# A change to a kernel

A Trainium2 kernel in raw Bass. Each change is traced through the code before it is run; then its result is given, and at the end why.

## The inputs

From the reference program:

~~~python
D_MODEL = 1024
BATCH = 1
SEQ = 512
DEPTH = 2
HEAD_DIM = 64
ROPE_THETA = 10000.0
BLOCK = 128
NORM_EPS = 1e-6
NEG_INF = -1e30
DA_HEADS = D_MODEL // (2 * HEAD_DIM)
DA_QK = DA_HEADS * 2 * HEAD_DIM
DA_V = DA_HEADS * 2 * HEAD_DIM
WINDOW = 128
SW_HEADS = D_MODEL // HEAD_DIM
SW_KV_HEADS = 4
SW_GROUP = SW_HEADS // SW_KV_HEADS
FFN_HIDDEN = ((8 * D_MODEL // 3 + 255) // 256) * 256
N_A = DEPTH // 2
N_B = DEPTH - N_A
GRID_W = 64
CTX_LEN = 256
A_WIDTH = 512
B_WIDTH = 512
A_CONV = 3
B_CONV = 31
AB_IN = 3 * A_WIDTH + 2 * B_WIDTH
AB_OUT = A_WIDTH + B_WIDTH
N_HEADS = 16
N_KV_HEADS = 4
Q_GROUP = N_HEADS // N_KV_HEADS
Q_W = N_HEADS * HEAD_DIM
KV_W = N_KV_HEADS * HEAD_DIM
D_FF = 2816
FFN_CONV = 3
EPS = 1e-6
NEG_INF_2 = -1e30
N_EVEN = (DEPTH + 1) // 2
N_ODD = DEPTH // 2
_drawn_inputs = setup_inputs
def setup_inputs(seed=0):
    out = dict(first_inputs(seed))
    for name, value in second_inputs(seed + 1).items():
        if name != "x":
            out[name + "_2"] = value
    return out
def setup_inputs(seed=0):
    import zlib
    import numpy as np
    out = dict(_drawn_inputs(seed))
    spreads = {}
    factors = {'ffn_norm': 3.273,
     'da_q_norm': 3.487,
     'da_k_norm': 3.353,
     'da_lambda': 3.36,
     'da_subln': 3.102,
     'kv_norm': 8.0,
     'k_norm': 8.0,
     'sw_q_norm': 8.0,
     'sw_sinks': 30.795,
     'ctx_2': 12.54,
     'norm_mix_2': 8.0,
     'norm_ffn_2': 64.0,
     'conv_b_bias_2': 200.0,
     'ln_b_gain_2': 200.0,
     'ln_b_bias_2': 200.0,
     'sinks_2': 8.0,
     'final_norm_2': 24.229,
     'c_ctx_2': 3.214,
     'conv_b_2': 6.582,
     'w_qkv_2': 2.681,
     'w_o_2': 2.706}
    for name, (base, spread) in spreads.items():
        noise = np.random.default_rng([zlib.crc32(name.encode()), seed]).standard_normal(out[name].shape)
        drawn = base * np.exp(spread * noise) if base else spread * noise
        out[name] = __import__('jax').numpy.asarray(drawn.astype(out[name].dtype))
    for name, factor in factors.items():
        out[name] = (out[name] * factor).astype(out[name].dtype)
    return out
~~~

## The kernel

This version passes the check below. Parts that the changes do not touch are left out, as marked.

~~~python
import math
import numpy as np
import concourse.bass as bass
from concourse import mybir
from contextlib import ExitStack
F32 = mybir.dt.float32
F32R = mybir.dt.float32r
BF16 = mybir.dt.bfloat16
I32 = mybir.dt.int32
ALU = mybir.AluOpType
ACT = mybir.ActivationFunctionType
AX = mybir.AxisListType.X
# ... lines 13 to 17 left out
ALL = SEQ + CTX
# ... lines 19 to 28 left out
SUM_TILE = 1
# ... lines 30 to 44 left out
def make_plan():
# ... lines 46 to 48 left out
    def add(kind, blocks, **kw):
        st = dict(kind=kind, nb=blocks, loads0=list(loads), **{key + "0": v for key, v in n.items()}, **kw)
        n["block"] += blocks
        if kind == "heads":
# ... lines 53 to 55 left out
        elif kind in ("kv", "q"):
# ... lines 57 to 62 left out
        n["tile"] += {"ffn": blocks // 2, "cffn": blocks // 2, "mix_b": blocks}.get(kind, 0)
        n["gate"] += {"ffn": blocks // 2, "cffn": blocks // 2, "mix_a": blocks // 2, "mix_c": blocks // 2}.get(kind, 0)
        n["conv"] += blocks if kind == "cffn" else 0
        if kind == "resid":
            st.setdefault("feed", None)
            st["feed0"] = 8 * n["hset"]
        if kw.get("squares"):
            st["sq0"] = 8 * n["rms"]
        if stages[-1]["kind"] == "norm" and stages[-1].get("late"):
            st["late"] = stages[-1]
        stages.append(st)
    def norm(**kw):
        stages.append(dict(kind="norm", lin0=n["lin"], norm0=n["norm"], hset0=n["hset"], rms0=n["rms"], ht0=n["ht"], **kw))
        n["norm"] += 0 if kw.get("late") else 1
        n["ht"] += 0 if kw.get("late") else 1
        n["rms"] += 1
        n["hset"] += 0 if kw.get("final") else 1
    def ffn(up_kind, layer, toks, tag, next_toks, gates=None, feed=None):
        t0 = tile = 0
        last_tile, loads = [None] * 4, [0] * 4
        def mod_of(groups, per):
# ... lines 84 to 86 left out
            m = dict(layer=layer, n0=tile, per=per, count=min(per * groups, 48 - tile), before=list(last_tile),
# ... lines 88 to 102 left out
    add("heads", 8, w="da_qkv")
    add("resid", KT_D, k=KT_D, toks=SEQ, w="da_wo", src="O", gates=None, squares=SEQ, ready=7)
# ... lines 105 to 107 left out
    add("kv", 2, w="sw_kv", tag="a", ctx=False, wgain="kv_norm")
    add("q", 4, w="sw_q", tag="a", ctx=False, wgain="attn_norm1")
# ... lines 110 to 116 left out
    layernorm = dict(kind="layernorm", lin0=n["lin"], tile0=n["tile"])
    stages.append(layernorm)
    n["tile"] += 4
    add("resid", KT_D, k=KT_D, toks=ALL, w="w_out", src="A", gates=(0, 16), squares=ALL, ready=4)
    layernorm["after"] = stages[-1]
# ... lines 122 to 124 left out
    add("kv", 2, w="g_kv", tag="b", ctx=True)
    add("q", 4, w="g_q", tag="b", ctx=True)
# ... lines 127 to 130 left out
    for st, after in zip(stages, stages[1:]):
        if st["kind"] == "norm" and after["kind"] == "kv" and not st.get("late"):
            st["kv"] = after
    ring = [st for st in stages if "nb" in st]
    for st, after in zip(ring, ring[1:] + [None]):
        st["after"] = after
# ... lines 137 to 142 stand in the diff
        e = math.floor(math.log2(rest))
        q = math.floor(rest / 2.0 ** (e - 9)) * 2.0 ** (e - 9)
        parts.append(q)
        rest -= q
    return parts + [rest]
def program(nc, dram, out):
    stages = make_plan()
    stack = ExitStack()
    with stack:
# ... lines 152 to 229 left out
        psum = stack.enter_context(nc.psum_tensor("psum", [P, 8 * 512], F32))
# ... lines 231 to 233 left out
        def ps_of(st, s, a=0, b=ALL):
# ... lines 235 to 241 left out
        s_mm = sem("block_multiplied")
        s_ev = sem("psum_evacuated")
# ... lines 244 to 277 left out
        names = ("pj", "trq", "sc", "tra", "av", "otr",
                 "pje", "qte", "ex", "ate", "osq", "ohi",
                 "rms", "rope", "mx", "comb", "osb", "osc", "olo",
                 "pr", "por", "whi", "wlo")
        s_da = {k: sem(f"da_{k}") for k in names}
        sw_names = ("kpj", "ktr", "pj", "trq", "sc", "tre", "av", "spr",
                    "kpe", "khi", "pje", "rot", "qhi", "ex", "ete", "invb", "ohi", "sinke",
                    "krms", "krope", "klo", "rms", "rope", "qlo", "mx", "sinkx", "inv", "vzero", "invw", "osb", "olo", "kpr", "pr", "whi")
        only_a = ("krms", "kpr", "rms", "pr")
        s_swt = {t: {k: sem(f"sw{t}_{k}") for k in sw_names if t == "a" or k not in only_a}
                 for t in ("a", "b")}
        def tap_sum(c):
# ... lines 290 to 295 stand in the diff
        LOADS_MOD = [sum(-(-(st["mod"]["count"] - u) // st["mod"]["per"]) for st in stages
                         if st.get("mod") and st["mod"]["layer"] == 0 and u < st["mod"]["per"]) for u in range(4)]
        MOD_TILES = 48
# ... lines 299 to 308 left out
        def gain_of(st, kt, c):
            if isinstance(st["gain"], tuple):
# ... lines 311 to 316 left out
        def key_tiles(st, t):
            loc = [t - 1, t, t + 1] if st["ctx"] else [t - 1, t]
            return [j for j in loc if 0 <= j < 4] + ([4, 5] if st["ctx"] else [])
# ... lines 320 to 322 left out
        def span(st, p, x):
            n = P * len(key_tiles(st, p // 2 % 4))
            if st["ctx"]:
# ... lines 326 to 329 left out
        def out_bank(st, m):
            return 5 if st["ctx"] else 4 + m % 2
        def e_slot(st, p, x):
            wide = 5 * P if st["ctx"] else 2 * P
            return wide * (2 * (p % 2) + x)
# ... lines 335 to 349 left out
        def turn_bank(st, what, n):
            return 6 + turn_order(st).index((what, n)) % 2
        def turn_before(st, what, n):
            at = turn_order(st).index((what, n))
# ... lines 354 to 359 left out
        def kv_buf(st, a, b):
            return (work if st["ctx"] else kv_tmp)[:, a:b]
        def slot_of(st, b):
            if st["kind"] == "heads":
                return 3 * D, 0, 3 * D * (b % 2), 0
            if st["kind"] in ("kv", "q"):
                return 2 * D, 2 * D * (b % 2), 3 * D * (b % 2), 2 * (b % 2)
            return st["k"] * P, D * (b % 4), D * (b % 4), b % 4
        def loads_of(st, b, grp=None):
            per = {"heads": 1, "kv": 2, "q": 2}.get(st["kind"], 4)
            idx = slot_of(st, b)[3]
            return st["loads0"][idx] + (b // per if grp is None else grp) + 1
        block = stack.enter_context(nc.Block())
        @block.sync
        def _(sp):
# ... lines 375 to 387 left out
            def load_mod(m, g, slot):
                before = m["before"][slot] if isinstance(g, int) and g == 0 else m["n0"] + m["per"] * (g - 1) + slot
                if before is not None:
                    sp.wait_ge(s_modd, before + (MOD_TILES * m["layer"] + 1))
                sp.dma_start(mod_w[slot], dram["w_mod"][m["per"] * g + (MOD_TILES * m["layer"] + m["n0"] + slot), :, :])\
                  .then_inc(s_modl[slot], 16)
            def load(st, b, bi, wait, ncol_src=None):
                n, raw, _, idx = slot_of(st, b)
                if not (isinstance(wait, int) and wait <= 0):
                    sp.wait_ge(s_lo, wait)
                sp.dma_start(w_raw[:, raw:raw + n], dram[st["w"]][bi, :, :]).then_inc(s_loaded[idx], 16)
            for st in stages:
# ... lines 400 to 402 left out
                prev = st["before"]
                if st["kind"] == "heads":
                    def load_part(bi, part):
                        cols = slice(D * part, D * (part + 1))
                        sp.dma_start(w_raw[:, cols], dram[st["w"]][bi, :, cols]).then_inc(s_loaded[part], 16)
# ... lines 408 to 416 left out
                    sp.dma_start(X[:, :, SEQ:ALL], dram["ctx"]).then_inc(s_ctx, 16)
                elif st["kind"] in ("kv", "q"):
                    for b in range(nb):
                        same = prev["kind"] in ("kv", "q")
                        load(st, b, b, b0 + b - 1 if same or b >= 2 else b0)
                else:
                    linear = prev is not None and prev["kind"] not in ("heads", "kv", "q")
                    m = st.get("mod")
# ... lines 425 to 451 left out
        def _(pool):
            pool.wait_ge(s_const, 1)
            def root(a, b, ready, value, done):
                pool.wait_ge(ready, value)
                pool.tensor_tensor(tok_r[:, a:b], tok_ms[:, a:b], half[:, a:b], ALU.pow).then_inc(done, 1)
            def root_of_sum(a, b, ready, value, done):
                pool.wait_ge(ready, value)
# ... lines 459 to 532 left out
            for st in stages:
                if st["kind"] == "norm":
                    root(0, st["toks"] // P, s_ms, st["rms0"] + 1, s_pw)
                elif st["kind"] == "mix_a":
# ... lines 537 to 542 left out
                elif st["kind"] == "layernorm":
                    root(0, 6, s_ln["ms"], 1, s_ln["pw"])
                elif st["kind"] == "heads":
# ... lines 546 to 560 left out
                elif st.get("w") == "fup0_2":
# ... lines 562 to 564 left out
                    pool.memset(sw_va, 0.0).then_inc(s_swt["a"]["vzero"], 1)
                elif st["kind"] == "kv" and st["tag"] == "a":
                    for t in range(4):
                        root(8 + 4 * (t % 2), 12 + 4 * (t % 2), s_swt["a"]["krms"], t + 1, s_swt["a"]["kpr"])
                elif st["kind"] == "kv":
                    pool.wait_ge(s_mm, st["block0"])
                    pool.memset(sw_va, 0.0)
                    pool.memset(sw_vb[:], 0.0).then_inc(s_swt["b"]["vzero"], 1)
                elif st["kind"] == "q":
                    S = s_swt[st["tag"]]
# ... lines 575 to 579 left out
                    for m in range(-2, 17):
                        if m >= 1:
                            widen(m - 1)
                        if m < 14 and not st["ctx"]:
                            root(q_root(m + 2), q_root(m + 2) + 4, S["rms"], m + 3, S["pr"])
        @block.scalar
        def _(act):
# ... lines 587 to 618 left out
                act.activation(masks_b[:], masks[:], ACT.Copy).then_inc(s_constb, 1)
            def split(st, b, bi, grp=None):
                n, raw, off, idx = slot_of(st, b)
# ... lines 622 to 629 stand in the diff
                if st.get("wgain"):
                    for k in range(KT_D):
                        r = act.activation(w_hi[:, off + 256 * k:off + 256 * (k + 1)], w_raw[:, raw + 256 * k:raw + 256 * (k + 1)],
                                           ACT.Copy, scale=vcol(st["wgain"], k))
                else:
                    r = act.activation(w_hi[:, off:off + n], w_raw[:, raw:raw + n], ACT.Copy)
                r.then_inc(s_hi, 1)
                act.drain()
            def linear(st, evac):
                nb = st["nb"]
                m = st.get("mod")
                if m and m["n0"] == 0:
                    act.wait_ge(s_cl, 16 * (m["layer"] + 1))
                    act.activation(mod_c[:], mod_c[:], ACT.Silu).then_inc(s_cact, 1)
                    act.drain()
# ... lines 645 to 652 stand in the diff
                            ahead(s, i)
# ... lines 654 to 660 stand in the diff
                    if s < 1:
                        ahead(s, g)
                    elif st["after"] is not None:
                        nxt = st["after"]
                        if nxt["kind"] in ("heads", "kv", "q"):
                            if s == 2:
                                split(nxt, 0, 0)
                        else:
                            split(nxt, s - 1, s - 1)
# ... lines 670 to 717 left out
            def tap_products(first, last):
                u = padded(SUM_TILE)
                for j in range(first, min(last, TAPS)):
# ... lines 721 to 745 left out
            def evac_mix_c(st):
                def f(b, s, i):
# ... lines 748 to 754 left out
                    if b >= 2 * SUM_TILE + 2:
                        first = 3 * (b - 2 * SUM_TILE - 2)
                        tap_products(first, first + 3)
# ... lines 758 to 772 left out
            def norm(st):
                if st.get("kv"):
                    split(st["kv"], 1, 1)
                for kt in range(KT_D):
                    act.wait_ge(s_ht, 8 * st["ht0"] + kt + 1)
                    for a, b, c in segs(st["toks"]):
                        dst = (hc_hi if c else hx_hi)[:, kt, :]
                        if isinstance(st["gain"], tuple):
# ... lines 781 to 785 left out
            def heads(st):
                S = s_da
                def evac_proj(n, t, par, first=False):
                    bank = t if first else t % 2
                    root = tok_r[:, t:t + 1]
                    act.wait_ge(S["pj"], n + 1)
                    if first and t == 0:
                        act.wait_ge(s_pw, 1)
                    act.activation(da_qk[:, t, :], pb[:, bank, 0:256], ACT.Copy, scale=root)
                    if not (isinstance(n, int) and n < 2):
# ... lines 796 to 798 left out
                    if t == 0 and not (isinstance(n, int) and n < 8):
                        act.wait_ge(S["av"], n - 4)
                    act.activation(da_v[:, par, t, :], pb[:, bank, 256:384], ACT.Copy, scale=root).then_inc(S["pje"], 1)
# ... lines 802 to 805 left out
                def weights(j, i):
                    act.wait_ge(S["tra"], j + 1)
                    if not (isinstance(j, int) and j < 2):
# ... lines 809 to 827 left out
                def slot(h, par, i, first=False, more=True, new=True):
                    j = 4 * h + i
                    for c in range(2):
                        u = 2 * i + c
                        act.wait_ge(S["mx"], 8 * h + (u + 1))
                        act.activation(work[:, 1024 * (i % 2) + 512 * c:1024 * (i % 2) + 512 * c + (i + 1) * P],
                                       pb[:, 2 + c, 0:(i + 1) * P], ACT.Exp, bias=neg_max[:, u:u + 1],
                                       accum_out=row_sum[:, u:u + 1]).then_inc(S["ex"], 1)
                    if not (first and i == 0):
                        weights(j - 1, (i - 1) % 4)
                    if i == 1 and not first:
                        output_squares(h - 1)
                    if i == 3 and not first:
                        outputs_high(h - 1)
                    if new:
                        for part in (FIRST_REFILL if first else REFILL)[i]:
# ... lines 844 to 848 left out
                    elif more:
                        turned(j + 3, i - 1, 1 - par)
                evac_proj(0, 0, 0, first=True)
                evac_proj(1, 1, 0, first=True)
                constants()
                evac_proj(2, 2, 0, first=True)
                evac_proj(3, 3, 0, first=True)
                for t in range(3):
                    turned(t, t, 0)
                for i in range(4):
                    slot(0, 0, i, first=True)
# ... lines 860 to 865 left out
                for i in range(4):
                    slot(6, 0, i, new=False)
                    if i in (1, 2):
# ... lines 869 to 874 stand in the diff
            def keys_turned(st, t):
                S = s_swt[st["tag"]]
                act.wait_ge(S["ktr"], t + 1)
# ... lines 878 to 880 left out
            def kv(st):
                S = s_swt[st["tag"]]
                nt = 6 if st["ctx"] else 4
                def root(t):
                    return tok_r[:, t:t + 1] if st.get("late") else 1.0
                if st.get("late"):
                    split(st, 1, 1)
                    act.wait_ge(s_pw, st["late"]["rms0"] + 1)
                for n in range(2 * nt):
                    t = n % nt
                    if n == 2:
                        split(st["after"], 0, 0)
# ... lines 893 to 914 left out
            def swa(st):
                S = s_swt[st["tag"]]
                def evac_proj(m):
# ... lines 918 to 920 left out
                    root = 1.0 if st["ctx"] else tok_r[:, m % 4:m % 4 + 1]
                    r = act.activation(sw_raw[:, m % 2, :], pb[:, 0, 0:256], ACT.Copy, scale=root)
                    if not st["ctx"]:
                        r = act.activation(sw_sq[:, m % 2, SEQ:ALL], pb[:, 0, 0:256], ACT.Square, scale=root)
                    r.then_inc(S["pje"], 1)
# ... lines 926 to 930 left out
                def exps(p, x):
                    hh = HALF_HEADS[p % 2][x]
                    col = 4 * (p // 2 % 4) + hh
                    act.wait_ge(S["mx"], 2 * p + x + 1 if st["ctx"] else p + 1)
                    w0, w1 = span(st, p, x)
                    e = e_slot(st, p, x)
                    root = 1.0 if st["ctx"] else tok_r[:, q_root(p // 2) + hh:q_root(p // 2) + hh + 1]
                    r = act.activation(work[:, e:e + (w1 - w0)], psum[:, w0:w1], ACT.Exp, bias=neg_max[:, col:col + 1],
                                       scale=root, accum_out=row_sum[:, col:col + 1])
                    if st["ctx"] or x == 1:
                        r.then_inc(S["ex"], 1)
# ... lines 942 to 967 left out
                def refill(b, part):
# ... lines 969 to 972 left out
                    if st.get("wgain"):
# ... lines 974 to 982 left out
                keys_turned(st["before"], (6 if st["ctx"] else 4) - 1)
                evac_proj(1)
                turned(0)
                split(st, 1, 1)
                turned(1)
                for p in range(34):
# ... lines 989 to 1006 left out
                    if half and m < 14:
                        turned(m + 2)
                    if half and m:
# ... lines 1010 to 1017 stand in the diff
                    if not st.get("final") and not st.get("late"):
                        norm(st)
                elif k == "heads":
                    heads(st)
                elif k == "kv":
                    kv(st)
                elif k == "q":
                    swa(st)
                elif k == "layernorm":
# ... lines 1027 to 1031 left out
        def _(dve):
# ... lines 1033 to 1106 left out
            def split(st, b, bi, grp=None):
                n, raw, off, idx = slot_of(st, b)
                dve.wait_ge(s_hi, st["block0"] + bi + 1)
                if st.get("wgain"):
                    for k in range(KT_D):
                        r = low_weights(st, off, raw, k)
                else:
                    r = dve.tensor_tensor(w_lo[:, off:off + n], w_raw[:, raw:raw + n], w_hi[:, off:off + n].bitcast(F32),
                                          ALU.subtract)
                r.then_inc(s_lo, 1)
                dve.drain()
# ... lines 1118 to 1121 left out
            def linear(st, evac):
                nb = st["nb"]
                m = st.get("mod")
                if m:
                    dve.wait_ge(s_cact, m["layer"] + 1)
                def mod(s, i):
                    if not m or s >= m["per"] or (isinstance(i, int) and m["per"] * i + s >= m["count"]):
# ... lines 1129 to 1133 left out
                                                     accum_out=mods[:, m["layer"], c, bass.ds(m["per"] * i + (m["n0"] + s), 1)])
                    r.then_inc(s_modd, 1)
                    dve.drain()
# ... lines 1137 to 1144 stand in the diff
                            ahead(s, i)
                            evac(4 * i + s, s, i)
# ... lines 1147 to 1153 stand in the diff
                for s in range(4):
                    if s < 1:
                        ahead(s, g)
                    elif st["after"] is not None:
                        nxt = st["after"]
                        if nxt["kind"] in ("heads", "kv", "q"):
                            if s == 2:
                                split(nxt, 0, 0)
                        else:
                            split(nxt, s - 1, s - 1)
                    evac(4 * g + s, s, g)
                    mod(s, g)
            def evac_resid(st):
# ... lines 1167 to 1172 left out
                def f(b, s, i):
                    dve.wait_ge(s_mm, b + (st["block0"] + 1))
                    for a, e, c in segs(toks):
                        if st["gates"] is None:
# ... lines 1177 to 1185 left out
                    elif st["squares"]:
# ... lines 1187 to 1208 left out
            def low_part(q, src, toks, value, tile=None, hi=a_hi, lo=a_lo):
                dve.wait_ge(s_ahi, value)
                t = q if tile is None else tile
# ... lines 1212 to 1227 left out
            def neighbours(dst, src, prev, nxt, toks, last=None):
# ... lines 1229 to 1234 left out
                if last is not None:
# ... lines 1236 to 1252 left out
            def conv_taps(first, last):
# ... lines 1254 to 1256 left out
                for tap in range(first, last):
# ... lines 1258 to 1262 left out
                    elif j < 30:
# ... lines 1264 to 1341 left out
            def norm(st):
# ... lines 1343 to 1347 left out
                if st.get("kv"):
                    split(st["kv"], 1, 1)
                dve.wait_ge(s_rb, st["norm0"] + 1)
                if st.get("final"):
# ... lines 1352 to 1356 left out
                mod = isinstance(st["gain"], tuple)
# ... lines 1358 to 1384 left out
            def rotate(x, t1, t2, tc, ts, done=None):
# ... lines 1386 to 1391 left out
                if done is not None:
                    r.then_inc(done, 1)
                dve.drain()
            def heads(st):
                S = s_da
                def rope(n, t):
                    t1, t2 = work[:, 2560:2816], work[:, 2816:3072]
                    x = da_qk[:, t, :]
                    dve.wait_ge(S["pje"], n + 1)
# ... lines 1401 to 1409 left out
                def combine(h, par, i):
                    e0 = work[:, 1024 * (i % 2):1024 * (i % 2) + (i + 1) * P]
                    e1 = work[:, 1024 * (i % 2) + 512:1024 * (i % 2) + 512 + (i + 1) * P]
                    dve.wait_ge(S["ex"], 8 * h + (2 * i + 2))
# ... lines 1414 to 1429 left out
                def outputs_low(h):
                    dve.wait_ge(S["ohi"], h + 1)
                    dve.scalar_tensor_tensor(o_lo[:, h, :], pb[:, 6, :], sub_gain[:, 0:1], o_hi[:, h, :].bitcast(F32),
                                             ALU.mult, ALU.subtract).then_inc(S["olo"], 1)
# ... lines 1434 to 1444 left out
                def slot(h, par, i, first=False, more=True, new=True):
# ... lines 1446 to 1452 left out
                    if i == 1 and not first:
# ... lines 1454 to 1456 left out
                    elif more:
                        rope(j + 3, i - 1)
                    if i == 2 and not first:
                        output_norm(h - 1)
                    if i == 3 and not first:
                        outputs_low(h - 1)
                    combine(h, par, i)
                    if new:
                        for part in (FIRST_REFILL if first else REFILL)[i]:
# ... lines 1466 to 1476 left out
                for i in range(4):
                    slot(0, 0, i, first=True)
# ... lines 1479 to 1484 left out
                for i in range(4):
                    slot(6, 0, i, new=False)
                    if i in (1, 2):
# ... lines 1488 to 1493 stand in the diff
            def kv(st):
                S = s_swt[st["tag"]]
                nt = 6 if st["ctx"] else 4
                k_tab = kv_tmp[:, 2560:3072]
                if st.get("late"):
                    split(st, 1, 1)
# ... lines 1500 to 1506 left out
                for t in range(nt):
# ... lines 1508 to 1510 left out
                    if not st["ctx"]:
                        mean_squares(kv_buf(st, 1024 + 256 * (t % 2), 1280 + 256 * (t % 2)).rearrange("p (n f) -> p n f", n=4),
                                     8 + 4 * (t % 2), 4, HD, S["krms"])
                    if t < 4:
                        if st["ctx"]:
# ... lines 1516 to 1522 left out
                    if not st["ctx"]:
# ... lines 1524 to 1527 left out
                    elif t < 4:
# ... lines 1529 to 1533 left out
                    if t == 1:
                        split(st["after"], 0, 0)
# ... lines 1536 to 1543 left out
            def swa(st):
                S = s_swt[st["tag"]]
                t1, t2 = sw_t[:, 0, :], sw_t[:, 1, :]
                sinks = neg_sink[:, 1 if st["ctx"] else 0, :]
                def rotated(m):
                    x, t = sw_raw[:, m % 2, :], m % 4
                    dve.wait_ge(S["pje"], m + 1)
                    if st["ctx"]:
                        rotate(x, t1, t2, over(axial[:, 2, t, :], 4), over(axial[:, 3, t, :], 4), S["rot"])
                    else:
                        if m >= 4:
                            dve.wait_ge(S["ex"], 2 * m - 6)
# ... lines 1556 to 1569 left out
                def maxima(p):
# ... lines 1571 to 1573 left out
                    if st["ctx"]:
# ... lines 1575 to 1604 left out
                def inverses(m):
                    if m:
                        dve.wait_ge(S["invw"], m)
                    dve.wait_ge(S["ex"], 4 * m + 4 if st["ctx"] else 2 * m + 2)
# ... lines 1609 to 1617 left out
                def low_outs(m):
# ... lines 1619 to 1621 left out
                    dve.tensor_tensor(o_lo[dst], sw_osb[:].rearrange("p (a n) -> p a n", a=2),
                                      o_hi[dst].bitcast(F32), ALU.subtract).then_inc(S["olo"], 1)
                    dve.drain()
                def refill(b, part):
# ... lines 1626 to 1631 left out
                    if st.get("wgain"):
# ... lines 1633 to 1644 left out
                split(st, 1, 1)
                for p in range(35):
# ... lines 1647 to 1655 left out
                    if half == 0 and 0 < m < 15 and not st["ctx"]:
# ... lines 1657 to 1660 left out
                    if half and m < 16:
                        sink_args(m)
                    if half and m < 14 and st["ctx"]:
# ... lines 1664 to 1671 stand in the diff
                    if st.get("gain") == (0, 0):
                        modulation()
                    norm(st)
                elif k == "heads":
                    heads(st)
                elif k == "kv":
                    kv(st)
                elif k == "q":
                    swa(st)
                elif k == "layernorm":
# ... lines 1682 to 1686 left out
        def _(pe):
            def three(dst, wh, wl, xh, xl, first, last, group=False):
                pe.matmul(dst, wh, xh, start=first, stop=False)
# ... lines 1690 to 1699 left out
            def norm(st):
                wide = st["toks"] == ALL
                pe.wait_ge(s_ev, st["lin0"] + 1)
                keep_busy(0, 20 if wide else 14)
# ... lines 1704 to 1706 left out
                if not st.get("final"):
                    keep_busy(2, 18 if wide else 12)
# ... lines 1709 to 1717 left out
            def layernorm(st):
                pair(st["after"], 0, 4)
# ... lines 1720 to 1738 left out
            def start(st, b):
                pe.wait_ge(s_lo, b + (st["block0"] + 1))
                pe.wait_ge(s_ev, b + (st["lin0"] + 1))
            def operand(st, k):
                if st["src"] == "H":
                    pe.wait_ge(s_h, 8 * (hset[0] - 1) + k + 1)
                elif st["src"] in ("A", "B"):
# ... lines 1746 to 1753 stand in the diff
                for a, e, c in segs(st["toks"]):
                    if st["src"] == "H":
                        xh, xl = (hc_hi[:, k, :], hc_lo[:, k, :]) if c else (hx_hi[:, k, :], hx_lo[:, k, :])
                    elif st["src"] == "A":
                        xh, xl = a_hi[:, k, a:e], a_lo[:, k, a:e]
                    else:
                        xh, xl = o_hi[:, k, :], o_lo[:, k, :]
                    r = three(ps_of(st, s, a, e), wh, wl, xh, xl, k == 0, k == st["k"] - 1)
                if k == st["k"] - 1:
                    r.then_inc(s_mm, 1)
            def pair(st, k0, k1):
                if k0 == 0:
                    start(st, 0)
                    start(st, 1)
                for k in range(k0, k1):
# ... lines 1769 to 1780 stand in the diff
                            start(st, 4 * i + s)
                            for k in range(st["k"]):
                                step(st, s, k)
            def heads(st):
                S = s_da
                def project(n, t, par, h):
                    if t == 0:
                        pe.wait_ge(s_lo, h + (st["block0"] + 1))
                    if not (isinstance(n, int) and n < 6):
                        pe.wait_ge(S["pje"], n - 1)
# ... lines 1791 to 1798 left out
                def turn_qk(n, t):
                    pe.wait_ge(S["rope"], n + 1)
                    if not (isinstance(n, int) and n < 1):
# ... lines 1802 to 1805 left out
                def scores(h, par, i, first):
# ... lines 1807 to 1809 left out
                    for c in range(2):
                        u = 2 * i + c
                        if not (first and i == 0):
                            pe.wait_ge(S["ex"], 8 * h + (u - 1))
# ... lines 1814 to 1820 left out
                def turn(j, i):
                    pe.wait_ge(S["comb"], j + 1)
                    if not (isinstance(j, int) and j < 2):
# ... lines 1824 to 1840 left out
                def slot(h, par, i, first=False, more=True):
                    j = 4 * h + i
                    scores(h, par, i, first)
                    if not more:
                        pair(st["after"], *((0, 1), (2, 3), (4, 5), (5, 6))[i])
                    if not (first and i == 0):
                        turn(j - 1, (i - 1) % 4)
                    if not more and i < 2:
                        pair(st["after"], 2 * i + 1, 2 * i + 2)
                    if i == 3 and not first:
                        pe.wait_ge(S["qte"], j + 3 if more else 32)
                        turn_outputs(h - 1)
                    if more and not (first and i < 2):
                        project(j + 4, i, 1 - par, h + 1)
                    if not (first and i == 0):
                        if i == 1 and not first:
                            pe.wait_ge(S["osb"], h)
                        values(j - 1, par if i else 1 - par, (i - 1) % 4)
                    if i == 3 and not first and more:
                        pe.wait_ge(S["olo"], h)
                    if i == 0:
                        turn_qk(j + 3, 3)
                    elif more:
# ... lines 1864 to 1881 left out
                pe.wait_ge(S["pje"], 1)
# ... lines 1883 to 1885 left out
                pe.wait_ge(S["pje"], 2)
# ... lines 1887 to 1889 left out
                pe.wait_ge(S["pje"], 4)
                pe.wait_ge(s_constb, 1)
                for i in range(4):
                    slot(0, 0, i, first=True)
# ... lines 1894 to 1901 left out
                pe.wait_ge(S["pje"], 32)
                for i in range(4):
                    slot(7, 1, i, more=False)
                turn(31, 3)
# ... lines 1906 to 1912 stand in the diff
                    xh, xl = h_tile(k, t)
                    r = pe.matmul(dst, xh, w_hi[:, off:off + 256], start=k == 0, stop=False)
                    if k == 0 and mark is not None:
# ... lines 1916 to 1919 left out
            def turn_keys(st, t):
                S = s_swt[st["tag"]]
# ... lines 1922 to 1928 left out
            def kv(st):
                S = s_swt[st["tag"]]
                nt = 6 if st["ctx"] else 4
                pe.wait_ge(s_lo, st["block0"] + 1)
                for k in range(KT_D):
                    pe.wait_ge(s_h, 8 * (hset[0] - 1) + k + 1)
                    w = slice(256 * k, 256 * (k + 1))
                    for t in range(nt):
                        if k == 0:
                            pe.wait_ge(s_ev, st["lin0"] + 1 + (t // 2 if st["ctx"] else t))
# ... lines 1939 to 1945 left out
                    if k == 3 and st.get("late"):
# ... lines 1947 to 1953 left out
            def swa(st):
                S = s_swt[st["tag"]]
                nt = 6 if st["ctx"] else 4
                def project(m, k0=0, k1=KT_D):
                    g, t = m // 4, m % 4
                    if t == 0 and k0 == 0:
                        pe.wait_ge(s_lo, st["block0"] + g + 1)
                    if k0 == 0 and m:
                        pe.wait_ge(S["pje"], m)
                    for k in range(k0, k1):
# ... lines 1964 to 1971 left out
                    if k1 == KT_D:
                        r.then_inc(S["pj"], 1)
                def bank_free(what, n):
                    before = turn_before(st, what, n)
                    if before is not None:
                        pe.wait_ge(S["qlo" if before[0] == "q" else "ete"], before[1] + 1)
# ... lines 1978 to 1984 left out
                def scores(p):
                    m, t, g = p // 2, p // 2 % 4, p // 8
                    loc = local_tiles(st, t)
                    n, k0 = P * len(loc), loc[0] * P
                    if p % 2 == 0:
                        pe.wait_ge(S["qlo"], m + 1)
                    if not st["ctx"]:
                        w0 = span(st, p, 0)[0]
                        if p >= 3:
                            pe.wait_ge(S["ex"], p - 2)
# ... lines 1995 to 1997 left out
                    for x in range(2):
                        hh = HALF_HEADS[p % 2][x]
                        qa, qb = sw_qa[:, m % 2, hh * P:(hh + 1) * P], sw_qb[:, m % 2, hh * P:(hh + 1) * P]
                        w0, w1 = span(st, p, x)
                        if st["ctx"]:
# ... lines 2003 to 2009 stand in the diff
                            for i, which in masked:
                                pe.matmul(psum[:, w0 + i * P:w0 + (i + 1) * P], ident_b[:], masks_b[:, which, :],
                                          start=False, stop=(i, which) == masked[-1])
                            pe.matmul(psum[:, w1 - CTX:w1], qa, sw_k[:, g, SEQ:ALL], start=True, stop=False)
                            pe.matmul(psum[:, w1 - CTX:w1], qb, sw_k[:, g, SEQ:ALL], start=False, stop=True)\
# ... lines 2015 to 2021 stand in the diff
                        r.then_inc(S["sc"], 1)
                def turn(p, c):
                    n = chunk0(st, p) + c
                    if st["ctx"]:
                        pe.wait_ge(S["ex"], 2 * p + 2)
                    else:
                        pe.wait_ge(S["ex"], p + 1)
# ... lines 2029 to 2035 left out
                def values(p, c):
# ... lines 2037 to 2040 left out
                    shared = 1 if st["ctx"] else 2
# ... lines 2042 to 2055 left out
                turn_keys(st["before"], nt - 1)
# ... lines 2057 to 2062 left out
                for p in range(33):
                    m, half = p // 2, p % 2
                    parts = len(chunks(st, p - 1)) if p else 0
                    k0 = 4 * half
# ... lines 2067 to 2070 left out
                    if parts > 1:
                        turn(p - 1, 1)
                    if half and m < 14:
# ... lines 2074 to 2079 stand in the diff
                        turn(p - 1, 2)
                    if m < 13:
                        project(m + 3, k0 + 2, k0 + 4)
                    for c in range(1, parts):
# ... lines 2084 to 2089 stand in the diff
                    if not st.get("late"):
                        norm(st)
                    hset[0] += 0 if st.get("final") else 1
                elif k == "heads":
                    heads(st)
                elif k == "kv":
                    kv(st)
                elif k == "q":
                    swa(st)
                elif k == "layernorm":
# ... lines 2100 to 2102 left out
def kernel(**inputs):
# ... lines 2104 to 2108 left out
    def blocks(w, tiles, k0=0, k=KT_D):
        w = w[k0 * P:(k0 + k) * P].reshape(k, P, -1, P)[:, :, tiles, :]
        return np.ascontiguousarray(w.transpose(2, 1, 0, 3)).reshape(len(tiles), P, k * P)
    def wide(parts):
# ... lines 2113 to 2116 left out
    dram["ctx"] = a["ctx_2"][0].reshape(CTX, KT_D, P).transpose(2, 1, 0)
# ... lines 2118 to 2149 left out
    dram["da_qkv"] = np.stack([wide([w[:, j * D + h * P:j * D + (h + 1) * P] for j in range(3)]) for h in range(8)])
# ... lines 2151 to 2153 left out
    dram["sw_kv"] = np.stack([wide([w[:, 0:256]]), wide([w[:, 256:512]])])
    dram["sw_q"] = np.stack([wide([a["sw_w_q"][0][:, 256 * g:256 * (g + 1)]]) for g in range(4)])
# ... lines 2156 to 2162 left out
    dram["g_kv"] = np.stack([wide([w[:, 1024:1280]]), wide([w[:, 1280:1536]])])
    dram["g_q"] = np.stack([wide([w[:, 256 * g:256 * (g + 1)]]) for g in range(4)])
# ... lines 2165 to 2174 left out
    for name, value in dram.items():
        arrays[f"in_{name}"] = np.ascontiguousarray(value)
        aps[name] = nc.dram_tensor(f"in_{name}", value.shape, mybir.dt.from_np(value.dtype), kind="ExternalInput").ap()
    out = nc.dram_tensor("out", (P, KT_D, SEQ), F32, kind="ExternalOutput").ap()
# ... lines 2179 to 2181 left out
~~~

## The check

Each version is built for the chip and then run in the instruction-level simulator with its race detector on. The run must end, and the outputs must be finite and agree with the reference within bounds. A version can fail by a data race, a semaphore race, a deadlock, NaN or inf, wrong values, a read of memory that it has not written, or a refusal by the build. The simulator fills memory that was never written with NaN and refuses most reads of bytes that still belong to an earlier tile.

## Change 1, to the kernel above

~~~diff
--- before.py
+++ after.py
@@ -137,6 +137,7 @@
     for st, before in zip(ring, [None] + ring[:-1]):
         st["before"] = before
     return stages
+ATTENTION = ("heads", "kv", "q")
 def trig_split(period):
     parts, rest = [], period
     for _ in range(2):
@@ -290,6 +291,7 @@
             return sw_vb[:, c, 0:TAP_COLS]
         def taps_added(j):
             return 16 * (j // 2)
+        OUT_SPLITS = (22, 24, 28, 30)
         FIRST_REFILL, REFILL = ((), (0,), (1,), (2,)), ((0, 1), (), (), (2,))
         LOADS_IN = 4
         SQ_SLOT = (0, 1, 3)
@@ -622,8 +624,8 @@
                 act.wait_ge(s_loaded[idx], 16 * loads_of(st, b, grp))
                 B = st["block0"] + bi
                 wide = ("heads", "kv", "q")
-                back = 1 if st["kind"] in wide or (isinstance(bi, int) and bi < 2 and st["before"]["kind"] in wide) else 3
-                if st["kind"] not in wide and isinstance(bi, int) and bi < 2 and st["before"]["kind"] == "heads":
+                back = 1 if st["kind"] in wide else 3
+                if st["kind"] not in wide and isinstance(bi, int) and bi < 2 and st["before"]["kind"] in wide:
                     back = bi + 1
                 if not (isinstance(B, int) and B - back < 1):
                     act.wait_ge(s_mm, B - back)
@@ -645,8 +647,6 @@
                 def ahead(s, grp):
                     b = s + 3
                     split(st, b % 4, 4 * grp + b, grp + (b // 4))
-                if st["before"]["kind"] in ("heads", "kv", "q"):
-                    split(st, 2, 2)
                 if nb > 8:
                     with act.Fori(0, (nb - 4) // 4) as i:
                         for s in range(4):
@@ -654,7 +654,8 @@
                             evac(4 * i + s, s, i)
                 elif nb == 8:
                     for s in range(4):
-                        ahead(s, 0)
+                        if s or st["before"]["kind"] not in ATTENTION:
+                            ahead(s, 0)
                         evac(s, s, 0)
                 g = nb // 4 - 1
                 for s in range(4):
@@ -869,6 +870,8 @@
                         split(st["after"], i - 1, i - 1)
                 for i in range(4):
                     slot(7, 1, i, more=False, new=False)
+                    if i < 2:
+                        split(st["after"], i + 2, i + 2)
                 weights(31, 3)
                 output_squares(7)
                 outputs_high(7)
@@ -1010,8 +1013,8 @@
                         outs(m - 1)
                     if m in (2, 3, 6, 7):
                         refill(m // 4 + 2, p % 4)
-                    if p in (26, 30):
-                        split(st["after"], p // 30, p // 30)
+                    if p in OUT_SPLITS:
+                        split(st["after"], OUT_SPLITS.index(p), OUT_SPLITS.index(p))
             for st in stages:
                 k = st["kind"]
                 if k == "norm":
@@ -1137,8 +1140,6 @@
                 def ahead(s, grp):
                     b = s + 3
                     split(st, b % 4, 4 * grp + b)
-                if st["before"]["kind"] in ("heads", "kv", "q"):
-                    split(st, 2, 2)
                 if nb > 8:
                     with dve.Fori(0, (nb - 4) // 4) as i:
                         for s in range(4):
@@ -1147,7 +1148,8 @@
                             mod(s, i)
                 elif nb == 8:
                     for s in range(4):
-                        ahead(s, 0)
+                        if s or st["before"]["kind"] not in ATTENTION:
+                            ahead(s, 0)
                         evac(s, s, 0)
                         mod(s, 0)
                 g = nb // 4 - 1
@@ -1488,6 +1490,8 @@
                         split(st["after"], i - 1, i - 1)
                 for i in range(4):
                     slot(7, 1, i, more=False, new=False)
+                    if i < 2:
+                        split(st["after"], i + 2, i + 2)
                 outputs(7, 1)
                 output_norm(7)
                 outputs_low(7)
@@ -1664,8 +1668,8 @@
                         q_low(m + 2)
                     if (p - 1) // 2 in (2, 3, 6, 7):
                         refill((p - 1) // 8 + 2, (p - 1) % 4)
-                    if p in (26, 30):
-                        split(st["after"], p // 30, p // 30)
+                    if p in OUT_SPLITS:
+                        split(st["after"], OUT_SPLITS.index(p), OUT_SPLITS.index(p))
             for st in stages:
                 k = st["kind"]
                 if k == "norm":
@@ -1746,8 +1750,8 @@
                     pe.wait_ge(s_a, st["tile0"] - st["k"] + k + 3)
                 elif st["before"]["kind"] == "heads":
                     pe.wait_ge(s_da["olo"], k + 1)
-                elif k == 0:
-                    pe.wait_ge(s_swt[st["before"]["tag"]]["olo"], 16)
+                else:
+                    pe.wait_ge(s_swt[st["before"]["tag"]]["olo"], 8 * (k // 4) + 4 * (k // 2 % 2) + 4)
             def step(st, s, k):
                 off = D * s
                 wh, wl = w_hi[:, off + k * P:off + (k + 1) * P], w_lo[:, off + k * P:off + (k + 1) * P]
@@ -1769,12 +1773,25 @@
                     operand(st, k)
                     step(st, 0, k)
                     step(st, 1, k)
+            def begun(st, s, k0, k1):
+                if k0 == 0:
+                    start(st, s)
+                for k in range(k0, k1):
+                    operand(st, k)
+                    step(st, s, k)
             def linear(st):
-                pair(st, st.get("ready", 0), st["k"])
-                for s in (2, 3):
-                    start(st, s)
-                    for k in range(st["k"]):
-                        step(st, s, k)
+                if st["before"] is not None and st["before"]["kind"] == "heads":
+                    for s in range(4):
+                        begun(st, s, 7, 8)
+                elif st["before"] is not None and st["before"]["kind"] == "q":
+                    for s in range(4):
+                        begun(st, s, 6, 8)
+                else:
+                    pair(st, st.get("ready", 0), st["k"])
+                    for s in (2, 3):
+                        start(st, s)
+                        for k in range(st["k"]):
+                            step(st, s, k)
                 if st["nb"] > 4:
                     with pe.Fori(1, st["nb"] // 4) as i:
                         for s in range(4):
@@ -1906,7 +1923,10 @@
                 pe.wait_ge(S["olo"], 7)
                 pair(st["after"], 6, 7)
                 values(31, 1, 3)
+                pe.wait_ge(S["ex"], 64)
+                begun(st["after"], 2, 0, 7)
                 turn_outputs(7)
+                begun(st["after"], 3, 0, 7)
             def project256(dst, t, par, mark=None):
                 for k in range(KT_D):
                     off = 3 * D * par + 256 * k
@@ -2003,7 +2023,7 @@
                             if p:
                                 pe.wait_ge(S["ex"], 2 * p + x - 1)
                             r = pe.matmul(psum[:, w0:w0 + n], qa, sw_k[:, g, k0:k0 + n], start=True, stop=False)
-                            if m % 4 == 2 and p % 2 == 0 and x == 0:
+                            if m % 4 == 1 and p % 2 == 0 and x == 0:
                                 r.then_inc(s_mm, 1)
                             pe.matmul(psum[:, w0:w0 + n], qb, sw_k[:, g, k0:k0 + n], start=False, stop=False)
                             masked = [(i, 2 if j == t - 1 else 1) for i, j in enumerate(loc) if j != t]
@@ -2015,7 +2035,7 @@
                               .then_inc(S["sc"], 1)
                         else:
                             r = pe.matmul(psum[:, w0:w1], qa, sw_k[:, g, k0:k0 + n], start=False, stop=False)
-                            if m % 4 == 2 and p % 2 == 0 and x == 0:
+                            if m % 4 == 1 and p % 2 == 0 and x == 0:
                                 r.then_inc(s_mm, 1)
                             r = pe.matmul(psum[:, w0:w1], qb, sw_k[:, g, k0:k0 + n], start=False, stop=x == 1)
                     if not st["ctx"]:
@@ -2074,6 +2094,14 @@
                         turn_q(m + 2)
                     if m < 13:
                         project(m + 3, k0, k0 + 2)
+                    elif 27 <= p < 32:
+                        if p == 27:
+                            pe.wait_ge(S["pje"], 16)
+                        first = (0, 1, 2, 4, 5, 6)[p - 27]
+                        begun(st["after"], 0, first, (0, 1, 2, 4, 5, 6)[p - 26])
+                    elif p == 32:
+                        pe.wait_ge(S["ex"], 64 if st["ctx"] else 30)
+                        begun(st["after"], 3, 0, 6)
                     if parts:
                         values(p - 1, 0)
                     if parts > 2:
@@ -2084,6 +2112,10 @@
                         values(p - 1, c)
                     if half == 0 and m:
                         spread_inverse(m - 1)
+                wo = st["after"]
+                pe.wait_ge(S["ex"], 64 if st["ctx"] else 32)
+                begun(wo, 1, 0, 6)
+                begun(wo, 2, 0, 6)
             for st in stages:
                 k = st["kind"]
                 if k == "norm":
~~~

### Trace

**1. Hunks in order.**
- Plan: adds `ATTENTION`. Program: adds `OUT_SPLITS = (22, 24, 28, 30)`.
- ACT `split`: for a projection after any attention stage, `back` is `bi + 1` for blocks 0 and 1, and 3 for the other blocks. It touches `w_hi` slots and the `s_mm` wait.
- ACT and DVE `linear`: the opening `split(st, 2, 2)` goes, and `ahead(0, 0)` is skipped after attention.
- ACT and DVE `heads`: splits 2 and 3 move into the slots of head 7.
- ACT and DVE `swa`: four splits, at p = 22, 24, 28, 30.
- PE `operand`: graded `olo` waits for k.
- PE `begun`, `linear`: partial products, finished in `linear`.
- PE `heads` tail: blocks 2 and 3 start after `ex` 64.
- PE `scores`: the `s_mm` increment moves from m%4==2 to m%4==1.
- PE `swa`: block 0 in p 27 to 31, block 3 at p 32, blocks 1 and 2 after the loop.

**2. Split count.** Are all eight blocks split once, in order? Both projections shown are `resid` with `KT_D` = 8 blocks. Splits 0 to 3 happen in the attention stage. In `linear`, s = 1, 2, 3 give b = 4, 5, 6, and the final `ahead(0, 1)` gives block 7. ACT and DVE have the same sequence, so `s_hi` and `s_lo` rise in block order.

**3. `w_hi` slots after heads.** Heads block 6 occupies 0..3D and block 7 occupies 3D..6D. With B0 as the projection's first block, splits 0, 1, 2 wait for `s_mm` >= B0 - 1 (back 1, 2, 3), which means heads block 6 is multiplied. Split 3 has back 3 and waits for B0, so block 7 is multiplied as well. Slot 3 is 3D..4D, so that is the wait required. Head 7 is projected by `project(j + 4, ...)` in slots of head 6, before PE enters slot 7; ACT's wait in slot 7 is therefore no cycle. The line that increments there is left out, but its count is unchanged.

**4. `w_hi` slots after q.** Q block 2 is at 0..2D and block 3 at 3D..5D. Slots 0 and 1 need block 2 (B0 - 1), and slot 3 needs block 3 (B0). Slot 2, 2D..3D, is written by neither. Split 1's wait is looser than before (B0 then, B0 - 1 now), yet D..2D belongs to block 2 only. DVE's `w_lo` writes follow `s_hi`, hence the same `s_mm`. Whether anything hidden aliases the gap 2D..3D cannot be seen.

**5. Moved `s_mm` increment.** Does it come after the group's last projection? Group g ends with `project(4g + 3)`, issued in halves at p = 8g and 8g + 1. The increment sits on a score matmul at m = 4g + 1, p = 8g + 2. For g = 0 that is p = 2 after p = 1; for g = 3 it is p = 26 after p = 25. The Trainium skill's TensorE page has matmuls start and complete in program order, so the increment covers the projection. There are still four increments (m = 1, 5, 9, 13). ACT's split 3 at p = 30 needs the one at p = 26.

**6. Operand readiness in swa.** The formula equals 4(k//2) + 4: k 0,1 need 4; k 2,3 need 8; k 4,5 need 12; k 6,7 need 16. Group g spans four m values and 256 columns, or two k tiles, as `sw_osb` split with a=2 agrees; `low_outs` increments once per m. Tile pair g is complete at 4g + 4. The `dst` line is left out.

**7. Range of block 0.** The tuple gives p 27: 0..1, 28: 1..2, 29: 2..4, 30: 4..5, 31: 5..6. Together these are 0..6 with no gap. Blocks 3, 1, 2 take 0..6, and `linear` does 6..8 for each. For heads, `pair` covers 0..7 in slot 7 and the tail, `begun` covers 0..7 for blocks 2 and 3, and `linear` does 7..8. `s_mm` fires only at k = 7, in s order 0 to 3, so evacuations match their blocks.

**8. PSUM banks.** `ps_of` is left out; `o_hi[:, k, :]` is used whole, so these stages have 512 columns and a bank per block, taken as bank s. Heads: projection evacuates `t % 2`, scores use `2 + c`. Blocks 2 and 3 wait for `ex` 64, the last exponential, which itself waits on `mx`, so both readers of banks 2 and 3 are done. Swa: bank 0 is read by `evac_proj`; `pje` 16 is on the last read, the Square when not ctx. For tag a, `p >= 3` waits `p - 2`, a rotation of three; p = 29, 30, 31 would hold banks 3, 1, 2. Block 3 waits `ex` 30 and blocks 1 and 2 wait 32, which fits. For tag b, `ex` 64 covers all 32 pairs. Outputs use 4/5 or 5, turns 6/7.

**9. Accumulation bits.** Could another start clear a partial sum? The skill's PSUM page says `first_mm` clears a whole bank in its quadrants. Each open group has its own bank, and the last `project` in bank 0 is at p = 25, before p = 27. `spread_inverse` goes to a bank not printed. Bank 0 is unlikely, since projections were left half accumulated there across the same iterations, and a start there would have broken them.

**10. Deadlock.** PE p = 27 needs block 0's `s_lo`, from p = 22 on DVE, and ACT's split there needs PE p = 18. At p = 30 PE needs `olo` 12; m = 11's spread is issued at p = 24. At p = 32, `start(st, 3)` needs DVE and ACT past p = 30, which rests on PE work issued by p = 31; `values(31)`, queued behind it, feeds only later steps. The `turn(p - 1, ...)` calls of that iteration already demand `ex` 64 or 32. In the heads tail, `begun(..., 2, 0, 7)` needs splits placed before DVE's `outputs(7, 1)`, and `olo` 7 was already awaited. `turn_outputs(7)` precedes block 3's begin, and `olo` 8 is asked for only in `linear`. No cycle appears.

**11. Loads.** SP's waits for projection loads are left out. Splits 2 and 3 previously followed only splits 0 and 1 and the attention tail; a load tied to `s_lo` stays reachable.

**12. Weighing.** No printed line fails. The riskiest access is the early write of banks 1 to 3 during attention, closed by `pe.wait_ge(S["ex"], 64 if st["ctx"] else 32)` and its siblings. Hidden aliases, the spread's bank and SP's load waits leave some doubt. A pass is forecast.

Verdict before the run: it passes the check (chance of passing: 77 in 100).

### Result

The version passed the check. It also gave the right result on a Trainium2 chip.

## Why change 1 passed

A near version failed with a data race:

~~~text
PsumBankConflict: PSUM bank conflict (core 0): DVE READ(psum) and the earlier PE WRITE(psum) both use PSUM bank 1, partitions 0-31, and nothing orders them: the earlier instruction is PE instruction #4083 and engine DVE is only synchronized with PE instructions through #4077.
Prior Instruction I-17737 :  PE Matmult out=[dt.float32@psum_set+512:[[4096, 128], [1, 512]]] in=[dt.float32r@o_hi_set+3584:[[4096, 128], [1, 512]], dt.float32r@w_lo_set+1920:[[6144, 128], [1, 128]]] start_tensor_calc=False stop_tensor_calc=True tile_size=(128, 128) tile_position=(0, 0)  update:S[block_multiplied]++1
[cut]
~~~

From that version to this one:

~~~diff
--- before.py
+++ after.py
@@ -1785,5 +1785,5 @@
                         begun(st, s, 7, 8)
                 elif st["before"] is not None and st["before"]["kind"] == "q":
-                    for s in (0, 3, 1, 2):
+                    for s in range(4):
                         begun(st, s, 6, 8)
                 else:
~~~

The easiest place to break is the finish of the four open blocks after a "q" stage. Their sums stay in PSUM, and only `r.then_inc(s_mm, 1)` at the last k marks a block done. `s_mm` is a count and names no block. The evacuation waits with `dve.wait_ge(s_mm, b + (st["block0"] + 1))`, so block 1 takes the second increment as its own. `for s in range(4):` makes the second increment block 1's, although the blocks were begun in the order 0, 3, 1, 2.

The near version finished in `(0, 3, 1, 2)`, where the second increment is block 3's. Its message fits. The prior write goes to `psum_set+512` (bank 1) with `o_hi_set+3584` (7 × 512) and `w_lo_set+1920` (1024 + 7 × 128): block 1, k = 7. DVE was synchronized only through #4077, and that write is #4083. The six instructions from #4078 to #4083 match two steps of `three`, so #4077 is likely block 3's last matmul. The DVE read is likely block 1's evacuation.

The deciding rule, that finish order must equal block order, comes from the code. The skill's PSUM page makes the early access a bank collision. The near version on a chip: not run.

The trace in hindsight. The forecast was right. Step 7 decided it: it ties the increment at k = 7 and the order 0 to 3 to the evacuations, which is the line the near version broke. 

Some steps rested on left-out lines. Step 2's 8 blocks are printed for the projection after "heads", but the stages after "q" are not printed. Step 8 took bank s from the unprinted `ps_of` and guessed the banks of p = 29, 30, 31. Step 9 guessed at the bank of `spread_inverse`. Step 11 left SP's waits open.

The pass settles these doubts for the simulator; the correct chip run is separate evidence.

To carry over. When a change begins several PSUM groups early and finishes them later under one counting semaphore, check that the finish order equals the order in which the reader assigns counts to blocks, whatever order they were begun in.
